# Splitting the first item's row gather over two PSUM banks, and reordering the router ranking and gate transposes around it

A Trainium2 kernel in raw Bass, reviewed for correctness before it was run.

## The reference

~~~python
import math
import jax
import jax.numpy as jnp
from jax import lax
import numpy as np
D_MODEL = 1024
BATCH = 1
SEQ = 256
DEPTH = 1
D_MIX = D_MODEL
CONV_WIDTH = D_MIX // 2
CONV_GROUPS = 8
CONV_K = 3
GLA_WIDTH = D_MIX - CONV_WIDTH
GLA_HEADS = 4
GLA_DV = GLA_WIDTH // GLA_HEADS
GLA_DK = GLA_DV // 2
GLA_RANK = 16
GLA_NORMALIZER = 16.0
GLA_CHUNK = 64
N_EXPERTS = 32
TOP_K = 4
D_FF = D_MODEL
SWIGLU_LIMIT = 7.0
SWIGLU_ALPHA = 1.702
MOE_BLOCK = 256
RMS_EPS = 1e-5
D_IN = 3 * CONV_WIDTH + 2 * GLA_HEADS * GLA_DK + 2 * GLA_WIDTH + GLA_RANK
kernel_name = "hybrid_conv_gla_moe_block"
def rmsnorm(x, g):
    xf = x.astype(jnp.float32)
    y = xf * lax.rsqrt(jnp.mean(xf * xf, axis=-1, keepdims=True) + RMS_EPS)
    return (y * g.astype(jnp.float32)).astype(x.dtype)
def gla_chunked(q, k, v, log_a):
    bsz, nh, s, dk = q.shape
    dv = v.shape[-1]
    n = s // GLA_CHUNK
    q = q.reshape(bsz, nh, n, GLA_CHUNK, dk)
    k = k.reshape(bsz, nh, n, GLA_CHUNK, dk)
    v = v.reshape(bsz, nh, n, GLA_CHUNK, dv)
    b = jnp.cumsum(log_a.reshape(bsz, nh, n, GLA_CHUNK, dk), axis=3)
    b_last = b[..., -1:, :]
    q_dec = q * jnp.exp(b)
    k_dec = k * jnp.exp(-b)
    mask = jnp.tril(jnp.ones((GLA_CHUNK, GLA_CHUNK), dtype=bool))
    scores = jnp.where(mask, jnp.einsum('bhncd,bhnjd->bhncj', q_dec, k_dec), 0.0)
    o_intra = jnp.einsum('bhncj,bhnjv->bhncv', scores, v)
    kv = jnp.einsum('bhncd,bhncv->bhndv', k * jnp.exp(b_last - b), v)
    decay = jnp.exp(b_last[..., 0, :])
    def step(state, inp):
        dec, kv_n = inp
        return dec[..., None] * state + kv_n, state
    init = jnp.zeros((bsz, nh, dk, dv), q.dtype)
    _, s_before = lax.scan(step, init, (jnp.moveaxis(decay, 2, 0), jnp.moveaxis(kv, 2, 0)))
    s_before = jnp.moveaxis(s_before, 0, 2)
    o_inter = jnp.einsum('bhncd,bhndv->bhncv', q_dec, s_before)
    return (o_intra + o_inter).reshape(bsz, nh, s, dv)
def hybrid_mixer(h, w_in, conv_w, w_gk_up, b_gk_up, gla_norm_g, w_out):
    bsz, s, _ = h.shape
    sizes = [CONV_WIDTH, CONV_WIDTH, CONV_WIDTH, GLA_HEADS * GLA_DK, GLA_HEADS * GLA_DK,
             GLA_WIDTH, GLA_WIDTH, GLA_RANK]
    splits = [int(v) for v in np.cumsum(sizes)[:-1]]
    proj = h @ w_in
    u_h, gate_b, gate_c, q, k, v, g_out, gk_low = jnp.split(proj, splits, axis=-1)
    u = gate_c * u_h
    u_pad = jnp.pad(u, ((0, 0), (CONV_K - 1, 0), (0, 0)))
    conv = conv_w[0] * u_pad[:, 0:s]
    for i in range(1, CONV_K):
        conv = conv + conv_w[i] * u_pad[:, i:i + s]
    y_conv = gate_b * conv
    gk = gk_low @ w_gk_up + b_gk_up
    log_a = jax.nn.log_sigmoid(gk.astype(jnp.float32)) / GLA_NORMALIZER
    def heads(t, d):
        return t.astype(jnp.float32).reshape(bsz, s, GLA_HEADS, d).transpose(0, 2, 1, 3)
    o = gla_chunked(heads(q, GLA_DK) * (GLA_DK ** -0.5), heads(k, GLA_DK),
                    heads(v, GLA_DV), heads(log_a, GLA_DK))
    o = rmsnorm(o, gla_norm_g)
    o = o.transpose(0, 2, 1, 3).reshape(bsz, s, GLA_WIDTH).astype(h.dtype)
    y_gla = o * jax.nn.silu(g_out)
    return jnp.concatenate([y_conv, y_gla], axis=-1) @ w_out
def moe(h, w_router, b_router, w_gate_up, b_gate_up, w_down, b_down):
    bsz, s, d = h.shape
    t = bsz * s
    xf = h.reshape(t, d)
    logits = (xf @ w_router + b_router).astype(jnp.float32)
    top_v, top_i = lax.top_k(logits, TOP_K)
    gates = jax.nn.softmax(top_v, axis=-1).astype(h.dtype)
    tk = t * TOP_K
    e_flat = top_i.reshape(tk).astype(jnp.int32)
    tok_flat = jnp.repeat(jnp.arange(t, dtype=jnp.int32), TOP_K)
    gate_flat = gates.reshape(tk)
    counts = jnp.zeros((N_EXPERTS,), jnp.int32).at[e_flat].add(1)
    padded = ((counts + MOE_BLOCK - 1) // MOE_BLOCK) * MOE_BLOCK
    pad_end = jnp.cumsum(padded)
    pad_start = pad_end - padded
    grp_start = jnp.cumsum(counts) - counts
    order = jnp.argsort(e_flat, stable=True)
    e_sorted = e_flat[order]
    dest = pad_start[e_sorted] + (jnp.arange(tk, dtype=jnp.int32) - grp_start[e_sorted])
    n_rows = (-(-tk // MOE_BLOCK)) * MOE_BLOCK + N_EXPERTS * MOE_BLOCK
    n_blocks = n_rows // MOE_BLOCK
    row_tok = jnp.full((n_rows,), t, jnp.int32).at[dest].set(tok_flat[order])
    row_gate = jnp.zeros((n_rows,), h.dtype).at[dest].set(gate_flat[order])
    block_expert = jnp.minimum(
        jnp.searchsorted(pad_end, jnp.arange(n_blocks, dtype=jnp.int32) * MOE_BLOCK, side='right'),
        N_EXPERTS - 1).astype(jnp.int32)
    x_pad = jnp.concatenate([xf, jnp.zeros((1, d), xf.dtype)], axis=0)
    x_blocks = x_pad[row_tok].reshape(n_blocks, MOE_BLOCK, d)
    def expert_block(args):
        xb, eid = args
        gu = xb @ w_gate_up[eid] + b_gate_up[eid]
        gate = jnp.minimum(gu[:, :D_FF], SWIGLU_LIMIT)
        up = jnp.clip(gu[:, D_FF:], -SWIGLU_LIMIT, SWIGLU_LIMIT)
        glu = gate * jax.nn.sigmoid(gate * SWIGLU_ALPHA)
        return ((up + 1.0) * glu) @ w_down[eid] + b_down[eid]
    out = lax.map(expert_block, (x_blocks, block_expert)).reshape(n_rows, d)
    y = jnp.zeros((t + 1, d), h.dtype).at[row_tok].add(out * row_gate[:, None])[:t]
    return y.reshape(bsz, s, d)
def setup_inputs(seed: int = 0) -> dict:
    key = jax.random.key(seed)
    ks = jax.random.split(key, 17)
    f32 = jnp.float32
    def nrm(k, shape, scale):
        return jax.random.normal(k, shape, f32) * scale
    return {
        "x": nrm(ks[0], (BATCH, SEQ, D_MODEL), 1.0),
        "norm_mix_g": 1.0 + nrm(ks[1], (DEPTH, D_MODEL), 0.02),
        "w_in": nrm(ks[2], (DEPTH, D_MODEL, D_IN), D_MODEL ** -0.5),
        "conv_w": nrm(ks[3], (DEPTH, CONV_K, CONV_WIDTH), CONV_K ** -0.5),
        "w_gk_up": nrm(ks[4], (DEPTH, GLA_RANK, GLA_HEADS * GLA_DK), GLA_RANK ** -0.5),
        "b_gk_up": nrm(ks[5], (DEPTH, GLA_HEADS * GLA_DK), 0.1),
        "gla_norm_g": 1.0 + nrm(ks[6], (DEPTH, GLA_DV), 0.02),
        "w_out": nrm(ks[7], (DEPTH, D_MIX, D_MODEL), D_MIX ** -0.5),
        "norm_ffn_g": 1.0 + nrm(ks[8], (DEPTH, D_MODEL), 0.02),
        "w_router": nrm(ks[9], (DEPTH, D_MODEL, N_EXPERTS), D_MODEL ** -0.5),
        "b_router": nrm(ks[10], (DEPTH, N_EXPERTS), 0.01),
        "w_gate_up": nrm(ks[11], (DEPTH, N_EXPERTS, D_MODEL, 2 * D_FF), D_MODEL ** -0.5),
        "b_gate_up": nrm(ks[12], (DEPTH, N_EXPERTS, 2 * D_FF), 0.02),
        "w_down": nrm(ks[13], (DEPTH, N_EXPERTS, D_FF, D_MODEL), D_FF ** -0.5),
        "b_down": nrm(ks[14], (DEPTH, N_EXPERTS, D_MODEL), 0.02),
        "norm_final_g": 1.0 + nrm(ks[15], (D_MODEL,), 0.02),
    }
def reference(x, norm_mix_g, w_in, conv_w, w_gk_up, b_gk_up, gla_norm_g, w_out,
              norm_ffn_g, w_router, b_router, w_gate_up, b_gate_up, w_down, b_down,
              norm_final_g):
    for l in range(DEPTH):
        h = rmsnorm(x, norm_mix_g[l])
        x = x + hybrid_mixer(h, w_in[l], conv_w[l], w_gk_up[l], b_gk_up[l],
                             gla_norm_g[l], w_out[l])
        h = rmsnorm(x, norm_ffn_g[l])
        x = x + moe(h, w_router[l], b_router[l], w_gate_up[l], b_gate_up[l],
                    w_down[l], b_down[l])
    return rmsnorm(x, norm_final_g)
_drawn_inputs = setup_inputs
def setup_inputs(seed=0):
    import zlib
    import numpy as np
    out = dict(_drawn_inputs(seed))
    spreads = {}
    factors = {'gla_norm_g': 3.248,
     'b_router': 2.917,
     'b_gate_up': 6.225,
     'b_down': 7.204,
     'norm_final_g': 2.868}
    for name, (base, spread) in spreads.items():
        noise = np.random.default_rng([zlib.crc32(name.encode()), seed]).standard_normal(out[name].shape)
        drawn = base * np.exp(spread * noise) if base else spread * noise
        out[name] = jnp.asarray(drawn.astype(out[name].dtype))
    for name, factor in factors.items():
        out[name] = (out[name] * factor).astype(out[name].dtype)
    return out
~~~

## The kernel before

This version passed the check below.

Parts that the change does not touch are left out, as marked.

~~~python
import numpy as np
import concourse.bass as bass
from concourse import mybir
from contextlib import ExitStack
P = 128
D = 1024
T = 256
TT = T // P
KT = D // P
CONV = 512
CT = CONV // P
TAPS = 3
HEADS = 4
DK = 64
DV = 128
PAIRS = HEADS // 2
CH = 64
NCH = T // CH
RANK = 16
QUAD = 32
NORMALIZER = 16.0
E = 32
TOP = 4
F = 1024
LIMIT = 7.0
ALPHA = 1.702
EPS = 1e-5
SLOTS = 64
BLOCKS = T // SLOTS
EXTRA = T * TOP // SLOTS
TABLE = E + 2 * EXTRA
SPLITS = P // E
assert SPLITS == 4
COL_BGK, COL_GLA, COL_CONV, COL_FFN = 0, 2, 3, 3 + TAPS * CT
NCOLS = COL_FFN + KT
FIRST_KS = ((0, 1), (1, 2), (2, 4), (4, KT))
GPAD = 64
CHUNK = 4096
SLOT_BYTES = 4 * CHUNK
RING = 12
BIG = 3.0e38
MIX_CHUNKS = 8
MIX_SLOTS = 6
QK, VV, GG, UU, CC, BB, WO = range(7)
BLOCKED = (GG, UU, CC, BB)
PRODUCTS, SUMS, PARTS, QUADS = 7, 4, 4, 4
FIRST, SECOND = PRODUCTS * len(BLOCKED), PRODUCTS * (len(BLOCKED) + 1)
ITEM_CHUNKS = 6
HALF = 512
FREE = 11
ORDER = (FREE, 2, 3, 4, 5, 6, 7, 8, 9, 0, 1, 10)
IN_PARTS = {10: 2, 12: 4, 13: 2, 14: 2, 15: 2, 16: 2, 17: 2}
QUARTER = 256
BY_K = CHUNK // KT
HALVES = (0, 4 * BY_K, 8 * BY_K)
PIECES = {(E - 1, 3): HALVES, (E - 2, 4): HALVES, (E - 2, 5): HALVES,
          (E - 1, 4): (0, 2 * BY_K, 4 * BY_K, 8 * BY_K), (E - 1, 5): (0, 2 * BY_K, 6 * BY_K, 8 * BY_K)}
LAST = (E - 1) * ITEM_CHUNKS
SPARE = [ORDER[(LAST + ITEM_CHUNKS + j) % RING] for j in range(RING - ITEM_CHUNKS)]
DMA_SCRATCH = 1024
LOW = DMA_SCRATCH + 544
KEPT = 31168
# ... lines 63 to 69 left out
LOAD_ORDER = load_order()
PLACE_IN_ORDER = {item_chunk: g for g, item_chunk in enumerate(LOAD_ORDER)}
def place_in_order(it, j):
    return PLACE_IN_ORDER[it, j] if isinstance(it, int) else LAST + j
LOOP_FROM, LOOP_TO = 6, E - 4
PAIRED = range(LOOP_FROM, LOOP_TO)
COUNT_AT, FILL_AT, SUMS_AT, ROWS_AT = 4, 5, 4, (4, 5)
# ... lines 77 to 98 left out
LOADS = loads_by_chunk()
# ... lines 100 to 109 left out
def build(nc, x, x_cols, cols_in, w_qk, w_in, w_gk_down, w_gk_up, w_out, w_router, b_router, w_expert, b_gate_up, w_down_last, b_down, norm_final_g, out):
# ... lines 111 to 113 left out
    ALU = mybir.AluOpType
    ACT = mybir.ActivationFunctionType
    AX = mybir.AxisListType
# ... lines 117 to 120 left out
    with ctx:
        def sem(name):
            return ctx.enter_context(nc.semaphore(name))
# ... lines 124 to 200 left out
        slot1x = at("slot1x", [P, BLOCKS, P], slot_at(SPARE[0]) + 12288)
        act_last = at("act_last", [P, F // P, SLOTS], slot_at(SPARE[0]) + 14336)
        x_t_last = at("x_t_last", [P, KT, SLOTS], slot_at(SPARE[1]))
        p_t_last = at("p_t_last", [P, T], slot_at(SPARE[1]) + 2048)
        def act_of(it):
# ... lines 206 to 210 left out
        bank = [ctx.enter_context(nc.psum_tensor(f"bank{i}", [P, 512], f32)) for i in range(4)]
        y2 = [ctx.enter_context(nc.psum_tensor(f"y{t}", [P, 2, HALF], f32)) for t in range(TT)]
# ... lines 213 to 284 left out
        s_le = sem("logits_exp")
        s_cho = sem("chosen_ready")
        s_rk = sem("ranked")
        s_cnt = sem("counted")
        s_more = sem("more_ready")
        s_pref = sem("prefix_ready")
        s_hot = sem("hot_ready")
        s_tab = sem("table_summed")
        s_items = sem("items_ready")
        s_table = sem("table_ready")
        s_gt = sem("gates_transposed")
        s_gtk = sem("gates_t_ready")
        s_p0 = sem("first_p_row_ready")
        s_p = sem("p_row_ready")
        s_xg = sem("x_gathered")
        s_xr_a = sem("first_x_row_half_ready")
        s_xT_a = sem("first_x_half_turned")
        s_xt_a = sem("first_x_t_half_ready")
        s_xr = sem("x_row_ready")
        s_xT = sem("x_turned")
        s_xt = sem("x_t_ready")
        s_pt = sem("p_transposed")
        s_ptk = sem("p_t_ready")
        s_guk = sem("gate_up_kept")
        s_gu = sem("gate_up_transposed")
        s_gur = sem("gate_up_biased")
        s_gl = sem("gate_limited")
        s_ul = sem("up_limited")
        s_um = sem("up_times_gate")
        s_sig = sem("sigmoid_ready")
        s_av = sem("activation_ready")
# ... lines 316 to 336 left out
        PROJ = [(QK, 0), (QK, 1), ("gk", 0), (VV, 0), (VV, 1)]
        TURN_BANK = ((0, 3), (5, 6))
# ... lines 339 to 343 left out
            return chunk_view(BLOCKED[c], KT)[:, 4 * half:4 * half + 4, 2 * P * m:2 * P * (m + 1)]
        def h_block(half, t):
            return h_t[:, 4 * half:4 * half + 4, t * P:(t + 1) * P]
        def out_block(n, m, half):
            k = slice(0, CT) if half else slice(CT, KT)
            return ring[mix_slot(WO + n)][:, :].rearrange("p (q k c) -> p q k c", q=2, k=KT)[:, m, k, :]
        def y_block(half, t):
            k = slice(0, CT) if half else slice(CT, KT)
            return y_t[:, k, t * P:(t + 1) * P]
        def quad_of(x, m, t):
            return x[:, 2 * m:2 * m + 2, t * P:(t + 1) * P]
        out_a, out_b, out_c, out_d = ([bank[i][:, 0:2 * P] for i in banks] for banks in ((5, 1), (6, 4), (7, 7), (4, 2)))
        acc_a, acc_b, acc_c, acc_d = (bank[i][:, 0:2 * P].rearrange("p (a t) -> p a t", a=2) for i in (1, 2, 3, 0))
        def weights(it, j):
            return ring[expert_slot(it, j)][:, :].rearrange("p (k a n) -> p k a n", k=4, a=2)
        block = ctx.enter_context(nc.Block())
        @block.sync
        def _(sp):
            for i, (k0, k1) in enumerate(FIRST_KS):
                c = slice(GPAD + k0 * T if i else 0, GPAD + k1 * T)
                src = x_cols[P * c.start:P * c.stop].rearrange("(p n) -> p n", p=P)
                sp.dma_start(g_h[:, c], src).then_inc(s_xc[i], 16)
            sp.dma_start(wgk[:, :, :], w_gk_down.rearrange("p (k r) -> p k r", k=KT)).then_inc(s_small, 16)
            sp.dma_start(wgu[:, :, :], w_gk_up.rearrange("r (a p) -> r a p", p=P)).then_inc(s_small, 16)
            for t in range(TT):
                sp.dma_start(xs[:, t, :], x_v[:, t, :]).then_inc(s_x[t], 16)
            for c in range(1, MIX_CHUNKS):
                if c == MIX_SLOTS:
                    sp.dma_start(ring[FREE][:, :], w_expert[0, 0][:, 0:CHUNK]).then_inc(s_slot[FREE], 16)
                if c >= MIX_SLOTS:
                    sp.wait_ge(s_pj, PROJ.index((c - MIX_SLOTS, 1)) + 1)
# ... lines 375 to 464 left out
            sp.wait_ge(s_fin, 1)
            sp.dma_start(out_v[:, 0, HALF:D], y_out[:, 0, HALF:D]).then_inc(s_out, 16)
            sp.wait_ge(s_fin1, 1)
            sp.dma_start(out_v[:, 0, 0:HALF], y_out[:, 0, 0:HALF]).then_inc(s_out, 16)
            sp.wait_ge(s_fin, 2)
            sp.wait_ge(s_fin1, 2)
            sp.dma_start(out_v[:, 1, 0:HALF], y_out[:, 1, 0:HALF]).then_inc(s_out, 16)
            sp.wait_ge(s_fin, 3)
            sp.wait_ge(s_fin1, 3)
            sp.dma_start(out_v[:, 1, HALF:D], y_out[:, 1, HALF:D]).then_inc(s_out, 16)
            sp.wait_ge(s_out, 16 * 4)
        @block.gpsimd
        def _(pool):
# ... lines 478 to 497 left out
            link(pool.iota(slot1[:, :], pattern=[[0, 2], [1, SLOTS]], base=1,
                           channel_multiplier=0, allow_small_or_imprecise_dtypes=True))
            link(pool.iota(block_c[:, :], pattern=[[SLOTS, BLOCKS - 1]], base=SLOTS,
                           channel_multiplier=0, allow_small_or_imprecise_dtypes=True))
            link(pool.iota(boff_c[:, :], pattern=[[P, BLOCKS - 1]], base=P,
# ... lines 503 to 514 left out
            pool.wait_ge(s_used, LAST + ITEM_CHUNKS - RING + 1)
            pool.iota(slot1x[:, :, :], pattern=[[SLOTS, BLOCKS], [0, 2], [1, SLOTS]], base=1,
                      channel_multiplier=0, allow_small_or_imprecise_dtypes=True).then_inc(s_slot1x, 1)
            link(pool.memset(minus_half[:, :], -0.5))
# ... lines 519 to 523 left out
        def _(act_e):
            act_e.preload_act_table_set("natural_log_exp_and_others")
            for i, (k0, k1) in enumerate(FIRST_KS):
                c = slice(k0 * HALF, k1 * HALF)
                src = w_qk[P * c.start:P * c.stop].rearrange("(p n) -> p n", p=P)
                act_e.dma_start(ring[mix_slot(QK)][:, c], src).then_inc(s_qk[i], 16)
            act_e.dma_start(cols[:, :], cols_in).then_inc(s_cols, 16)
            act_e.wait_ge(s_const, 1)
            def square_sum(t, junk):
                act_e.activation(junk, xs[:, t, :], ACT.Square, accum_out=ss[:, t:t + 1]).then_inc(s_ss, 1)
            roots = [0]
            def rsqrt(t, total, plus):
# ... lines 536 to 565 left out
            def keep_part(c, p, product, src):
                act_e.wait_ge(s_prod, PRODUCTS * c + product)
                act_e.copy(parts_of[:, p, :, :], src).then_inc(s_part, 1)
            def keep_parts(c):
                act_e.wait_ge(s_quad, QUADS * c)
# ... lines 571 to 593 left out
            def keep_x2(turned, t, k0, k1, src_bank):
                act_e.wait_ge(s_tr, turned)
                c0 = k0 % 4 * P
                act_e.copy(h2[:, t, k0:k1, :],
                           src_bank[:, c0:c0 + (k1 - k0) * P].rearrange("p (a t) -> p a t", t=P)).then_inc(s_trA, 1)
            squares_done = [TT]
            def square_part(i, t, c0, c1):
                act_e.wait_ge(s_ss, squares_done[0])
                act_e.activation(bank[0][:, 0:c1 - c0], xs[:, t, c0:c1], ACT.Square, accum_out=ss3[:, i:i + 1]).then_inc(s_ss, 1)
                squares_done[0] += 1
            keep_x2(1, 0, 0, 4, bank[0])
# ... lines 605 to 613 left out
            keep_x2(3, 0, 4, 8, bank[3])
            keep_x2(4, 1, 0, 4, bank[5])
            act_e.wait_ge(s_x2, 8)
            square_part(3, 1, 768, 1024)
            act_e.wait_ge(s_parts, 1)
            act_e.copy(parts_sb[:, :], bank[4][:, P:2 * P]).then_inc(s_partk, 1)
            keep_x2(5, 1, 6, 8, bank[6])
            act_e.wait_ge(s_x2, 9)
            square_part(4, 1, 512, 768)
            act_e.wait_ge(s_rest, 2)
            act_e.wait_ge(s_ss, TT + 5)
            rsqrt(1, ss3[:, 4:5], rest[:, 2:3])
            act_e.wait_ge(s_lgk, 1)
            act_e.activation(ex[:, :, :], ex[:, :, :], ACT.Exp).then_inc(s_le, 1)
            for f in range(2):
                act_e.wait_ge(s_xg, 1)
                act_e.copy(x_row[:, f * 256:(f + 1) * 256], bank[3][:, f * 256:(f + 1) * 256]).then_inc((s_xr_a, s_xr)[f], 1)
            act_e.preload_act_table_set("sigmoid_and_others")
            def keep_gathered(it):
                act_e.wait_ge(s_xg, it + 1)
                act_e.copy(x_row[:, :], bank[3][:, :]).then_inc(s_xr, 1)
            def keep_p_t(it):
                act_e.wait_ge(s_pt, it + 1)
                act_e.copy(p_t_of(it)[:, :], bank[3][:, 0:T]).then_inc(s_ptk, 1)
            def keep_gate_up(it, h):
                act_e.wait_ge(s_used, used_after(it, 2 * h + 1))
                act_e.copy(gu_sb[:, h, :], bank[h][:, :]).then_inc(s_guk, 1)
            def sigmoid(it, h):
                act_e.wait_ge(s_gl, it * 2 + (h + 1))
                act_e.activation(act_of(it)[:, 4 * h:4 * h + 4, :], gu_b[:, 0, :, :], ACT.Sigmoid, scale=ALPHA).then_inc(s_sig, 1)
            def keep_z(it):
                act_e.wait_ge(s_dn, it + 1)
                act_e.copy(z[:, :], bank[0][:, :]).then_inc(s_z, 1)
            def evacuate(it, following):
                keep_p_t(it)
# ... lines 649 to 671 left out
            def squares(h, t, done, junk):
                c = slice(h * QUARTER, (h + 1) * QUARTER)
                act_e.activation(junk, y2[t][:, :, c], ACT.Square,
                                 accum_out=ssh[:, h, t:t + 1]).then_inc(done, 1)
            def last_item():
                act_e.preload_act_table_set("natural_log_exp_and_others")
                act_e.wait_ge(s_dnl, 1)
                act_e.copy(z[:, 0:QUARTER], bank[1][:, 0:QUARTER]).then_inc(s_zl, 1)
                act_e.wait_ge(s_yl, 2)
                squares(0, 0, s_sq, gu_sb[:, 0, :])
                act_e.wait_ge(s_xg2, 1)
                squares(0, 1, s_sq, x_t[:, :, :])
                act_e.wait_ge(s_dn, E)
                act_e.copy(z[:, QUARTER:HALF], bank[0][:, 0:QUARTER]).then_inc(s_z, 1)
            for it in range(LOOP_FROM):
                evacuate(it, it + 1)
# ... lines 688 to 712 left out
            act_e.wait_ge(s_pow, 1)
            scale(0, 0, HALF)
            act_e.wait_ge(s_pow, 2)
            scale(1, 0, QUARTER)
            scale(1, HALF, HALF + QUARTER)
        @block.vector
        def _(dve):
# ... lines 720 to 750 left out
            def twice(row):
                return row[:, :].rearrange("p (a t) -> p a t", a=1).broadcast_to([P, 2, T])
            def keep_scaled(n):
                what, i = PROJ[n]
# ... lines 755 to 895 left out
            dve.tensor_tensor(wr_g[:, :, :], wr[:, :, :],
                              cols[:, COL_FFN:COL_FFN + KT].rearrange("p (k a) -> p k a", a=1).broadcast_to([P, KT, E]),
                              ALU.mult).then_inc(s_wr, 1)
            dve.tensor_reduce(ident4[:, :], ident[:, :].rearrange("p (c e) -> p e c", c=SPLITS), AX.X, ALU.add).then_inc(s_id4, 1)
            dve.wait_ge(s_slot[mix_slot(WO)], 16)
            for n, done in enumerate((s_wsum, s_wsum2)):
# ... lines 902 to 944 left out
            def add_product(n, m, t, src):
                c = slice(HALF * n + 2 * P * m, HALF * n + 2 * P * (m + 1))
                dve.tensor_tensor(xs[:, t, c], xs[:, t, c], src[n], ALU.add).then_inc((s_xo, s_x2)[n], 1)
            dve.wait_ge(s_prod, FIRST + 1)
            add_product(0, 0, 0, out_a)
# ... lines 950 to 1000 left out
            def rank_and_place(t):
                dve.wait_ge(s_rk, t + 1)
                link(dve.scalar_tensor_tensor(out=rank1[:, t, :], in0=bank[5][:, t * E:(t + 1) * E], scalar=1.0,
                                              in1=chosen[:, t, :], op0=ALU.add, op1=ALU.mult))
                dve.tensor_scalar(p_row[:, t, :], slot1[:, 0:SLOTS], rank1[:, t, 0:1], rstd[:, t:t + 1],
                                  ALU.is_equal, ALU.mult).then_inc(s_p0, 1)
            dve.memset(four[:, :, TOP:8], BIG)
# ... lines 1008 to 1033 left out
            rank_and_place(1)
            link(dve.tensor_tensor(ex[:, :, :], lg[:, :, :], lmax[:, :, 0:1].broadcast_to([P, TT, E]), ALU.subtract))
            dve.sem_inc(s_lgk, 1)
            dve.wait_ge(s_le, 1)
            link(dve.tensor_tensor(ex[:, :, :], ex[:, :, :], chosen[:, :, :], ALU.mult))
            link(dve.tensor_reduce(ngt[:, :], ex[:, :, :], AX.X, ALU.add))
            link(dve.reciprocal(ngt[:, :], ngt[:, :]))
            dve.tensor_tensor(gates[:, :, :], ex[:, :, :],
                              ngt[:, :].rearrange("p (t a) -> p t a", a=1).broadcast_to([P, TT, E]), ALU.mult).then_inc(s_gtk, 1)
            dve.wait_ge(s_gtk, 1)
            def place_rows(e, slots):
                for t in range(TT):
                    dve.tensor_scalar(p_row[:, t, :], slots, rank1[:, t, ds(e, 1)], rstd[:, t:t + 1],
                                      ALU.is_equal, ALU.mult)
            def place_gates(e, slots2):
                for t in range(TT):
                    ins = dve.tensor_scalar(p_gate[:, t, :], slots2, rank1[:, t, ds(e, 1)],
                                            gates[:, t, ds(e, 1)], ALU.is_equal, ALU.mult)
                ins.then_inc(s_p, 1)
            def keep_turned(it):
                dve.wait_ge(s_xT, it + 1)
                g = cols[:, COL_FFN:COL_FFN + KT].rearrange("p (a f s) -> p a f s", a=2, s=1)
                dve.tensor_tensor(x_t_of(it)[:, :, :].rearrange("p (a f) s -> p a f s", a=2),
                                  bank[3][:, :].rearrange("p (f a s) -> p a f s", f=4, a=2),
                                  g.broadcast_to([P, 2, 4, SLOTS]), ALU.mult).then_inc(s_xt, 1)
            dve.tensor_copy(gates4[:, :, :, :], gates[:, :, :].rearrange("p t (a e) -> p t a e", a=1)
                            .broadcast_to([P, TT, SPLITS, E])).then_inc(s_gtk, 1)
            for i in range(2):
                dve.wait_ge((s_xT_a, s_xT)[i], 1)
                f = slice(2 * i, 2 * i + 2)
                dve.tensor_tensor(x_t[:, :, :].rearrange("p (a f) s -> p a f s", a=2)[:, :, f, :],
                                  bank[(2, 4)[i]][:, 0:256].rearrange("p (f a s) -> p a f s", f=2, a=2),
                                  cols[:, COL_FFN:COL_FFN + KT].rearrange("p (a f s) -> p a f s", a=2, s=1)[:, :, f, :]
                                  .broadcast_to([P, 2, 2, SLOTS]), ALU.mult).then_inc((s_xt_a, s_xt)[i], 1)
            place_gates(0, slot1[:, :])
            dve.wait_ge(s_gt, 1)
            dve.tensor_copy(gates_t[:, :, :], bank[6][:, 0:T].rearrange("e (t p) -> e t p", t=TT)).then_inc(s_gtk, 1)
            dve.wait_ge(s_cnt, 1)
            link(dve.tensor_copy(cnt[:, :], bank[7][0:E, 256:257]))
            dve.tensor_scalar(more[:, :], block_c[:, :], cnt[:, 0:1], None, ALU.is_lt).then_inc(s_more, 1)
            dve.wait_ge(s_bias, 16)
            def place_extras():
                dve.wait_ge(s_pref, 1)
                link(dve.tensor_reduce(n_f[0:1, 0:1], bank[3][0:1, 64:64 + BLOCKS - 1], AX.X, ALU.add))
                dve.tensor_scalar(n_items[0:1, 0:1], n_f[0:1, 0:1], float(E), None, ALU.add).then_inc(s_items, 1)
                link(dve.tensor_copy(place[:, :], bank[3][0:E, 0:BLOCKS - 1]))
                tot = BLOCKS - 1
                for b in range(1, BLOCKS - 1):
                    for a in range(b):
                        link(dve.tensor_tensor(place[:, b:b + 1], place[:, b:b + 1], bank[3][0:E, tot + a:tot + a + 1], ALU.add))
# ... lines 1084 to 1093 left out
            def activate_half(it, e, h):
# ... lines 1095 to 1097 left out
                dve.tensor_tensor(gu_b[:, :, :, :],
                                  bank[2][:, :].rearrange("p (f a s) -> p a f s", a=2, f=4),
                                  bias_t[:, :, 4 * h:4 * h + 4, ds(e, 1)]
                                  .broadcast_to([P, 2, 4, SLOTS]), ALU.add).then_inc(s_gur, 1)
                dve.wait_ge(s_gur, it * 2 + (h + 1))
                dve.tensor_scalar(gu_b[:, 0, :, :], gu_b[:, 0, :, :], LIMIT, None, ALU.min).then_inc(s_gl, 1)
# ... lines 1104 to 1112 left out
            def place_next(it):
                dve.wait_ge(s_pt, it + 1)
                place_rows(it + 1, slot1[:, 0:SLOTS])
                place_gates(it + 1, slot1[:, :])
            def activate(it):
# ... lines 1118 to 1125 left out
            def activate_last_two():
                a, b = E - 2, E - 1
                place_next(a)
                for h in range(2):
                    dve.wait_ge(s_gb, h + 1)
                    dve.tensor_copy(g_bc[:, h * HALF:(h + 1) * HALF], bank[3][:, :]).then_inc(s_gbk, 1)
                activate_half(a, a, 0)
                keep_turned(b)
# ... lines 1134 to 1136 left out
            def times_g(h, t, done):
                def part(x):
                    return x.rearrange("p (a n) -> p a n", a=2)[:, :, h * QUARTER:(h + 1) * QUARTER]
                dve.tensor_tensor(part(y_out[:, t, :]), y2[t][:, :, h * QUARTER:(h + 1) * QUARTER], part(g_bc[:, :]),
                                  ALU.mult).then_inc(done, 1)
            for it in range(LOOP_FROM):
# ... lines 1143 to 1152 left out
            with dve.If(n > E):
                dve.wait_ge(s_slot1x, 1)
                with dve.Fori(E, n) as it:
# ... lines 1156 to 1158 left out
                    dve.wait_ge(s_pt, it)
                    place_rows(e, s1[:, ds(b, SLOTS)])
                    place_gates(e, s1[:, ds(b, P)])
                    keep_turned(it)
# ... lines 1163 to 1179 left out
            dve.wait_ge(s_pow, 1)
            dve.tensor_scalar(y_out[:, 0, HALF:D], y_out[:, 0, HALF:D], rstd[:, 0:1], None, ALU.mult).then_inc(s_fin, 1)
            dve.wait_ge(s_pow, 2)
            for nn in range(2):
                c0 = nn * HALF + QUARTER
                dve.scalar_tensor_tensor(out=y_out[:, 1, c0:c0 + QUARTER], in0=y2[1][:, nn, QUARTER:HALF], scalar=rstd[:, 1:2],
                                         in1=g_bc[:, c0:c0 + QUARTER], op0=ALU.mult, op1=ALU.mult).then_inc(s_fin, 1)
        @block.tensor
        def _(pe):
# ... lines 1189 to 1320 left out
            for b in range(2):
                for a in range(PAIRS):
                    for t in range(TT):
                        h = 2 * a + b
                        c0 = a * T + t * P
                        mm(bank[(7, 4)[b]][:, c0:c0 + P], v_row[:, t, h * DV:(h + 1) * DV], sc[:, t, h, :],
                           start=a == 0 and t == 0, stop=False, skip_group_check=True)
            for a in range(PAIRS):
                for n in range(1, NCH):
                    for b in range(2):
                        r = slice(DK * b, DK * (b + 1))
                        c0 = a * T + n * CH
                        ins = mm(bank[(7, 4)[b]][:, c0:c0 + CH], state[r, n - 1, a, b, :], q_dec[r, a, n * CH:(n + 1) * CH],
                                 start=False, stop=a == 1 and n == NCH - 1, skip_group_check=True)
                        if a == 1 and n == NCH - 1:
                            ins.then_inc(s_o, 1)
# ... lines 1337 to 1342 left out
            pe.wait_ge(s_ygla, 2)
            def idle(n):
                for _ in range(n):
                    mm(bank[1][:, 0:P], ones[:, :], before[:, :], start=True, stop=True)
            def multiply_rows(acc, y, w, first, last, ks=range(CT)):
                for k in ks:
                    ins = mm(acc, y[:, k, :], w[:, k, :], start=first and k == 0, stop=last and k == CT - 1, skip_group_check=True)
                if CT - 1 in ks:
                    ins.then_inc(s_prod, 1)
# ... lines 1352 to 1371 left out
            def transpose_x(t, k0, k1):
                for k in range(k0, k1):
                    ins = nc.tensor.transpose(bank[TURN_BANK[t][k // 4]][:, k % 4 * P:(k % 4 + 1) * P],
                                              xs[:, t, k * P:(k + 1) * P], ident[:, :])
                ins.then_inc(s_tr, 1)
            def logits(ks, first=False, last=False):
                dst = bank[2][:, 0:P].rearrange("p (a e) -> p a e", a=SPLITS)
                for k in ks:
                    ins = mm(dst, h2[:, 1, k, :], wr_g[:, k, :].rearrange("p (a e) -> p a e", a=1).broadcast_to([P, SPLITS, E]),
                             start=first and k == ks[0], stop=last and k == ks[-1])
                if last:
                    ins.then_inc(s_lg, 1)
            def logits_in_parts():
                for i in range(KT // SPLITS):
                    for c in range(SPLITS):
                        k = i * SPLITS + c
                        ins = mm(bank[4][c * E:(c + 1) * E, P:2 * P], wr_g[:, k, :], h2[:, 0, k, :],
                                 start=i == 0, stop=i == KT // SPLITS - 1)
                ins.then_inc(s_parts, 1)
            def sum_parts():
                pe.wait_ge(s_partk, 1)
                mm(bank[4][:, 0:E], parts_sb[:, :], ident4[:, :], start=True, stop=True).then_inc(s_lg, 1)
            def gather(ts=range(TT)):
                for t in ts:
                    for a in range(2):
                        ins = mm(bank[3][a * SLOTS:(a + 1) * SLOTS, :], p_row[:, t, :], xs[:, t, a * HALF:(a + 1) * HALF],
                                 start=t == 0, stop=t == TT - 1)
                if TT - 1 in ts:
                    ins.then_inc(s_xg, 1)
            out_project_blocked()
            pe.wait_ge(s_slot[mix_slot(WO + 1)], 16 * 2)
            multiply_rows(out_a[1], y_block(0, 0), out_block(1, 0, 0), True, False)
            pe.wait_ge(s_wsum2, 2)
            multiply_rows(out_d[1], h_block(0, 1), out_block(1, 1, 0), True, False)
            pe.wait_ge(s_xo, 8)
            transpose_x(0, 0, 4)
            pe.wait_ge(s_wsum2, 3)
            pe.wait_ge(s_x2, 1)
            multiply_rows(out_a[1], y_sums[:, 1, :, :], out_block(1, 0, 0), False, True)
            multiply_rows(out_b[1], y_block(1, 0), out_block(1, 0, 1), True, True)
            pe.wait_ge(s_x2, 2)
            multiply_rows(out_d[1], h_block(1, 1), out_block(1, 1, 1), False, True)
            pe.wait_ge(s_x2, 6)
            transpose_x(0, 4, 6)
# ... lines 1416 to 1421 left out
            pe.wait_ge(s_wr, 1)
            pe.wait_ge(s_trA, 2)
            logits_in_parts()
            pe.wait_ge(s_wsum2, 4)
            pe.wait_ge(s_x2, 8)
            multiply_rows(out_c[1], y_block(1, 1), out_block(1, 0, 1), False, True, range(2))
            transpose_x(1, 6, 8)
            pe.wait_ge(s_id4, 1)
            sum_parts()
            multiply_rows(out_c[1], y_block(1, 1), out_block(1, 0, 1), False, True, range(2, CT))
            pe.wait_ge(s_trA, 3)
            logits(range(0, 2), first=True)
            pe.wait_ge(s_x2, 9)
            pe.wait_ge(s_trA, 4)
            transpose_x(1, 4, 6)
            logits(range(2, 4))
            logits(range(6, 8))
            pe.wait_ge(s_const, 3)
            pe.wait_ge(s_cho, 1)
            mm(bank[5][:, 0:E], before[:, :], chosen[:, 0, :], start=True, stop=True).then_inc(s_rk, 1)
            pe.wait_ge(s_trD, 1)
            logits(range(4, 6), last=True)
            pe.wait_ge(s_p0, 1)
            mm(bank[5][:, E:2 * E], ones[:, :], chosen[:, 0, :], start=True, stop=False)
            gather([0])
            pe.wait_ge(s_cho, 2)
            mm(bank[5][:, E:2 * E], before[:, :], chosen[:, 1, :], start=False, stop=True).then_inc(s_rk, 1)
            for t in range(TT):
                ins = mm(bank[7][0:E, 256:257], chosen[:, t, :], ones[:, 0:1], start=t == 0, stop=t == TT - 1)
            ins.then_inc(s_cnt, 1)
            idle(1)
            pe.wait_ge(s_p0, 2)
            gather([1])
            idle(2)
            nb = BLOCKS - 1
            def turn_gathered(it):
                pe.wait_ge(s_xr, it + 1)
                for f in range(4):
                    ins = nc.tensor.transpose(bank[3][:, f * P:(f + 1) * P], x_row[:, f * P:(f + 1) * P], ident[:, :])
                ins.then_inc(s_xT, 1)
            def turn_first():
                for i in range(2):
                    pe.wait_ge((s_xr_a, s_xr)[i], 1)
                    for f in range(2 * i, 2 * i + 2):
                        ins = nc.tensor.transpose(bank[(2, 4)[i]][:, f % 2 * P:(f % 2 + 1) * P], x_row[:, f * P:(f + 1) * P], ident[:, :])
                    ins.then_inc((s_xT_a, s_xT)[i], 1)
                    idle(1 - i)
                pe.wait_ge(s_gtk, 2)
                for t in range(TT):
                    ins = nc.tensor.transpose(bank[6][:, t * P:(t + 1) * P],
                                              gates4[:, t, :, :].rearrange("p a e -> p (a e)"), ident[:, :])
                ins.then_inc(s_gt, 1)
            turn_first()
            def count_extras():
                pe.wait_ge(s_more, 1)
                mm(bank[3][0:E, 0:nb], before[0:E, 0:E], more[:, :], start=True, stop=True)
                mm(bank[3][0:E, nb:2 * nb], ones[0:E, 0:E], more[:, :], start=True, stop=True)
                mm(bank[3][0:1, 64:64 + nb], ones[0:E, 0:1], more[:, :], start=True, stop=True).then_inc(s_pref, 1)
            def fill_table():
                pe.wait_ge(s_hot, 1)
                for a in range(2):
                    for b in range(nb):
# ... lines 1484 to 1487 left out
            def start_sums():
                pe.wait_ge(s_gtk, 3)
                pe.wait_ge(s_bdn, 16)
                for t in range(TT):
                    for nn in range(2):
                        i = 2 * t + nn
                        mm(y_ps[t][nn][:, :], gates_t[i * E:(i + 1) * E, t, :], bdn[i * E:(i + 1) * E, :],
                           start=False, stop=False, skip_group_check=True, tile_position=(i * E, 0))
            def gate_up(it, j, ks):
                h = j // 2
# ... lines 1498 to 1501 left out
                for kk in ks:
# ... lines 1503 to 1507 left out
                    for a in range(2):
                        ins = mm(bank[h][a * SLOTS:(a + 1) * SLOTS, :], x_t_of(it)[:, k, :], w[:, kk, a, :],
                                 start=k == 0, stop=k == KT - 1)
                    if isinstance(it, int) and it == 0 and j == 0 and kk < 3:
# ... lines 1512 to 1516 left out
            def down(it, j, ks):
# ... lines 1518 to 1521 left out
                for kk in ks:
# ... lines 1523 to 1525 left out
                    for a in range(2):
                        ins = mm(bank[0][a * SLOTS:(a + 1) * SLOTS, :], act_of(it)[:, k, :], w[:, kk, a, :],
                                 start=k == 0, stop=k == KT - 1)
                    if isinstance(it, int) and it == 0 and kk == 1:
# ... lines 1530 to 1549 left out
            def gather_next(it):
                pe.wait_ge(s_p, number(it) + 2)
                pe.wait_ge(s_ptk, number(it) + 1)
                gather()
            def scatter(it):
                pe.wait_ge(s_z, number(it) + 1)
                first = isinstance(it, int) and it == 0
                if first:
                    pe.wait_ge(s_gtk, 3)
                    pe.wait_ge(s_more, 1)
                for t in range(TT):
                    for nn in range(2):
                        r = slice(nn * SLOTS, (nn + 1) * SLOTS)
                        mm(y_ps[t][nn][:, :], p_t_of(it)[r, t * P:(t + 1) * P], z[r, :],
                           start=first, stop=False, skip_group_check=True).then_inc(s_y, 1)
            def products(it, following):
                known = it if isinstance(it, int) else None
                if known == 0:
                    pe.wait_ge(s_xt_a, 1)
                else:
                    pe.wait_ge(s_xt, number(it) + 1)
                gate_up(it, 0, range(4))
                turn_gates(it)
                gate_up(it, 1, range(4))
                if known == COUNT_AT:
                    pe.wait_ge(s_ptk, known + 1)
                    count_extras()
                if known == FILL_AT:
                    pe.wait_ge(s_ptk, known + 1)
                    fill_table()
                gate_up(it, 2, range(0, 2))
                if known == SUMS_AT:
                    start_sums()
                turn(it, 0)
                gate_up(it, 2, range(2, 4))
                gate_up(it, 3, range(4))
                pe.wait_ge(s_av, number(it) * 2 + 1)
                down(it, 4, range(0, 2))
                turn(it, 1)
                down(it, 4, range(2, 4))
                if known == COUNT_AT:
                    pe.wait_ge(s_hot, 1)
                if known == FILL_AT:
                    pe.wait_ge(s_table, 1)
                if following is not None:
# ... lines 1595 to 1599 left out
                scatter(it)
                if known in ROWS_AT:
                    t = ROWS_AT.index(known)
                    for nn in range(2):
                        mm(y_ps[t][nn][:, :], ident[:, :], xs[:, t, nn * HALF:(nn + 1) * HALF],
                           start=False, stop=False, skip_group_check=True)
            def broadcast_g(h):
                for k in range(4 * h, 4 * h + 4):
                    ins = mm(bank[3][:, k % 4 * P:(k % 4 + 1) * P], ident[0:KT, k:k + 1].broadcast_to([KT, P]), g8[:, :],
                             start=True, stop=True)
                ins.then_inc(s_gb, 1)
            def down_half(h, ks):
                w = ring[expert_slot(E - 1, 4 + h)][:, :].rearrange("p (k a n) -> p k a n", k=KT, a=2)
                for k in ks:
                    if k * BY_K in PIECES[E - 1, 4 + h]:
                        pe.wait_ge(s_piece[E - 1, 4 + h][PIECES[E - 1, 4 + h].index(k * BY_K)], 16)
                    for a in range(2):
                        ins = mm(bank[1 - h][a * SLOTS:(a + 1) * SLOTS, 0:QUARTER], act_last[:, k, :], w[:, k, a, :],
                                 start=k == 0, stop=k == KT - 1)
                return ins
            def scatter_half(h, done):
                for t in range(TT):
                    for nn in range(2):
                        r = slice(nn * SLOTS, (nn + 1) * SLOTS)
                        c = slice(h * QUARTER, (h + 1) * QUARTER)
                        mm(y_ps[t][nn][:, c], p_t_last[r, t * P:(t + 1) * P], z[r, c],
                           start=False, stop=False, skip_group_check=True).then_inc(done, 1)
            def products_last_two():
                a, b = E - 2, E - 1
# ... lines 1629 to 1685 left out
            with pe.If(n > E):
                with pe.Fori(E, n) as it:
                    pe.wait_ge(s_p, it + 1)
                    pe.wait_ge(s_ptk, it)
                    gather()
                    turn_gathered(it)
                    products(it, None)
_INS = ["x", "x_cols", "cols", "w_qk", "w_in", "w_gk_down", "w_gk_up", "w_out", "w_router", "b_router", "w_expert", "b_gate_up",
# ... lines 1694 to 1725 left out
def kernel(**inputs):
# ... lines 1727 to 1733 left out
    for name in _INS:
        a = _np.ascontiguousarray(inputs[name])
        arrays[f"in_{name}"] = a
        args.append(nc.dram_tensor(f"in_{name}", a.shape, _mybir.dt.from_np(a.dtype), kind="ExternalInput").ap())
    args.append(nc.dram_tensor("out", (1, T, D), _mybir.dt.float32, kind="ExternalOutput").ap())
# ... lines 1739 to 1742 left out
~~~

## The change

The change shortens the serial path from the router to the first expert's matmuls. The first gather is done in two 256-column halves in banks 3 and 4, so ScalarE can copy the first half while TensorE still computes the second. The first tile's rank product is issued ahead of two groups of logits, and the replicated-gates copy and its transposes move behind the first item's gathered rows and first weight chunk. Filler matmuls that the new order no longer needs are dropped.

~~~diff
--- before.py
+++ after.py
@@ -296,8 +296,9 @@
         s_gtk = sem("gates_t_ready")
         s_p0 = sem("first_p_row_ready")
         s_p = sem("p_row_ready")
         s_xg = sem("x_gathered")
+        s_xg_a = sem("first_rows_half_gathered")
         s_xr_a = sem("first_x_row_half_ready")
         s_xT_a = sem("first_x_half_turned")
         s_xt_a = sem("first_x_t_half_ready")
         s_xr = sem("x_row_ready")
@@ -355,8 +356,9 @@
         out_a, out_b, out_c, out_d = ([bank[i][:, 0:2 * P] for i in banks] for banks in ((5, 1), (6, 4), (7, 7), (4, 2)))
         acc_a, acc_b, acc_c, acc_d = (bank[i][:, 0:2 * P].rearrange("p (a t) -> p a t", a=2) for i in (1, 2, 3, 0))
         def weights(it, j):
             return ring[expert_slot(it, j)][:, :].rearrange("p (k a n) -> p k a n", k=4, a=2)
+        FIRST_ROWS = (3, 4)
         block = ctx.enter_context(nc.Block())
         @block.sync
         def _(sp):
             for i, (k0, k1) in enumerate(FIRST_KS):
@@ -625,10 +627,10 @@
             rsqrt(1, ss3[:, 4:5], rest[:, 2:3])
             act_e.wait_ge(s_lgk, 1)
             act_e.activation(ex[:, :, :], ex[:, :, :], ACT.Exp).then_inc(s_le, 1)
             for f in range(2):
-                act_e.wait_ge(s_xg, 1)
-                act_e.copy(x_row[:, f * 256:(f + 1) * 256], bank[3][:, f * 256:(f + 1) * 256]).then_inc((s_xr_a, s_xr)[f], 1)
+                act_e.wait_ge((s_xg_a, s_xg)[f], 1)
+                act_e.copy(x_row[:, f * 256:(f + 1) * 256], bank[FIRST_ROWS[f]][:, f * 256:(f + 1) * 256]).then_inc((s_xr_a, s_xr)[f], 1)
             act_e.preload_act_table_set("sigmoid_and_others")
             def keep_gathered(it):
                 act_e.wait_ge(s_xg, it + 1)
                 act_e.copy(x_row[:, :], bank[3][:, :]).then_inc(s_xr, 1)
@@ -1055,17 +1057,17 @@
                 g = cols[:, COL_FFN:COL_FFN + KT].rearrange("p (a f s) -> p a f s", a=2, s=1)
                 dve.tensor_tensor(x_t_of(it)[:, :, :].rearrange("p (a f) s -> p a f s", a=2),
                                   bank[3][:, :].rearrange("p (f a s) -> p a f s", f=4, a=2),
                                   g.broadcast_to([P, 2, 4, SLOTS]), ALU.mult).then_inc(s_xt, 1)
-            dve.tensor_copy(gates4[:, :, :, :], gates[:, :, :].rearrange("p t (a e) -> p t a e", a=1)
-                            .broadcast_to([P, TT, SPLITS, E])).then_inc(s_gtk, 1)
             for i in range(2):
                 dve.wait_ge((s_xT_a, s_xT)[i], 1)
                 f = slice(2 * i, 2 * i + 2)
                 dve.tensor_tensor(x_t[:, :, :].rearrange("p (a f) s -> p a f s", a=2)[:, :, f, :],
                                   bank[(2, 4)[i]][:, 0:256].rearrange("p (f a s) -> p a f s", f=2, a=2),
                                   cols[:, COL_FFN:COL_FFN + KT].rearrange("p (a f s) -> p a f s", a=2, s=1)[:, :, f, :]
                                   .broadcast_to([P, 2, 2, SLOTS]), ALU.mult).then_inc((s_xt_a, s_xt)[i], 1)
+            dve.tensor_copy(gates4[:, :, :, :], gates[:, :, :].rearrange("p t (a e) -> p t a e", a=1)
+                            .broadcast_to([P, TT, SPLITS, E])).then_inc(s_gtk, 1)
             place_gates(0, slot1[:, :])
             dve.wait_ge(s_gt, 1)
             dve.tensor_copy(gates_t[:, :, :], bank[6][:, 0:T].rearrange("e (t p) -> e t p", t=TT)).then_inc(s_gtk, 1)
             dve.wait_ge(s_cnt, 1)
@@ -1390,15 +1392,23 @@
                 ins.then_inc(s_parts, 1)
             def sum_parts():
                 pe.wait_ge(s_partk, 1)
                 mm(bank[4][:, 0:E], parts_sb[:, :], ident4[:, :], start=True, stop=True).then_inc(s_lg, 1)
-            def gather(ts=range(TT)):
-                for t in ts:
+            def gather():
+                for t in range(TT):
                     for a in range(2):
                         ins = mm(bank[3][a * SLOTS:(a + 1) * SLOTS, :], p_row[:, t, :], xs[:, t, a * HALF:(a + 1) * HALF],
                                  start=t == 0, stop=t == TT - 1)
-                if TT - 1 in ts:
-                    ins.then_inc(s_xg, 1)
+                ins.then_inc(s_xg, 1)
+            def gather_first(t):
+                for f in range(2):
+                    for a in range(2):
+                        c = slice(f * QUARTER, (f + 1) * QUARTER)
+                        ins = mm(bank[FIRST_ROWS[f]][a * SLOTS:(a + 1) * SLOTS, c], p_row[:, t, :],
+                                 xs[:, t, a * HALF + f * QUARTER:a * HALF + (f + 1) * QUARTER],
+                                 start=t == 0, stop=t == TT - 1, skip_group_check=True)
+                    if t == TT - 1:
+                        ins.then_inc((s_xg_a, s_xg)[f], 1)
             out_project_blocked()
             pe.wait_ge(s_slot[mix_slot(WO + 1)], 16 * 2)
             multiply_rows(out_a[1], y_block(0, 0), out_block(1, 0, 0), True, False)
             pe.wait_ge(s_wsum2, 2)
@@ -1433,27 +1443,26 @@
             logits(range(0, 2), first=True)
             pe.wait_ge(s_x2, 9)
             pe.wait_ge(s_trA, 4)
             transpose_x(1, 4, 6)
-            logits(range(2, 4))
-            logits(range(6, 8))
             pe.wait_ge(s_const, 3)
             pe.wait_ge(s_cho, 1)
             mm(bank[5][:, 0:E], before[:, :], chosen[:, 0, :], start=True, stop=True).then_inc(s_rk, 1)
+            logits(range(2, 4))
+            logits(range(6, 8))
             pe.wait_ge(s_trD, 1)
             logits(range(4, 6), last=True)
             pe.wait_ge(s_p0, 1)
             mm(bank[5][:, E:2 * E], ones[:, :], chosen[:, 0, :], start=True, stop=False)
-            gather([0])
+            gather_first(0)
             pe.wait_ge(s_cho, 2)
             mm(bank[5][:, E:2 * E], before[:, :], chosen[:, 1, :], start=False, stop=True).then_inc(s_rk, 1)
             for t in range(TT):
                 ins = mm(bank[7][0:E, 256:257], chosen[:, t, :], ones[:, 0:1], start=t == 0, stop=t == TT - 1)
             ins.then_inc(s_cnt, 1)
             idle(1)
             pe.wait_ge(s_p0, 2)
-            gather([1])
-            idle(2)
+            gather_first(1)
             nb = BLOCKS - 1
             def turn_gathered(it):
                 pe.wait_ge(s_xr, it + 1)
                 for f in range(4):
@@ -1464,9 +1473,9 @@
                     pe.wait_ge((s_xr_a, s_xr)[i], 1)
                     for f in range(2 * i, 2 * i + 2):
                         ins = nc.tensor.transpose(bank[(2, 4)[i]][:, f % 2 * P:(f % 2 + 1) * P], x_row[:, f * P:(f + 1) * P], ident[:, :])
                     ins.then_inc((s_xT_a, s_xT)[i], 1)
-                    idle(1 - i)
+            def turn_gates4():
                 pe.wait_ge(s_gtk, 2)
                 for t in range(TT):
                     ins = nc.tensor.transpose(bank[6][:, t * P:(t + 1) * P],
                                               gates4[:, t, :, :].rearrange("p a e -> p (a e)"), ident[:, :])
@@ -1568,8 +1577,10 @@
                     pe.wait_ge(s_xt_a, 1)
                 else:
                     pe.wait_ge(s_xt, number(it) + 1)
                 gate_up(it, 0, range(4))
+                if known == 0:
+                    turn_gates4()
                 turn_gates(it)
                 gate_up(it, 1, range(4))
                 if known == COUNT_AT:
                     pe.wait_ge(s_ptk, known + 1)
~~~

## The check

The check is the build for the chip, then a run in the instruction-level simulator with its race detector on. The run must end, and the outputs must be finite and agree with the reference within bounds. The ways it can end:

A. it passes
B. a data race: two accesses to the same memory (SBUF, PSUM or DRAM) that nothing orders, a PSUM bank conflict among them
C. a semaphore race: a wait that different increments can meet, or an increment or clear that is not ordered with a wait and can change what the wait sees
D. deadlock or hang: instructions wait on each other for ever, whether the build finds the cycle, the simulator stops, or the run times out
E. NaN or inf turns up in an output or on the way
F. wrong values: finite, but they differ from the reference by more than the check allows
G. a read of memory that was never written or still holds another tile's data, or an access out of bounds
H. the build refuses the kernel: no space, an operand or instruction that the hardware rules do not allow, or a check of the builder such as low-precision accumulation
I. the chip stops the program with an error

## The review, before the run

**Bank 4, new home of the second gathered half (riskiest).** `gather_first` writes `bank[4][..., 256:512]`.
- Its last earlier users are `logits_in_parts` (columns 128:256) and `sum_parts` (columns 0:32).
- ScalarE's `parts_sb` copy is ordered by `pe.wait_ge(s_partk, 1)`.
- VectorE's read of the first tile's logits must precede `chosen[:, 0, :]`. That precedes `s_cho` 1, `s_rk` 1 and `s_p0` 1, and TensorE waits `s_p0` 1 before `gather_first(0)`. The read itself is in omitted lines. `ex` is later built from `lg`, so a second PSUM read looks unlikely.
- The next writer is `turn_first` with i=1, in columns 0:256. It waits `s_xr` 1, which ScalarE raises after copying the bank 4 half.

**Accumulation bits.** With t=0, `start` clears bank 3 or bank 4 on quadrants 0–1 (a=0) and 2–3 (a=1). The t=1 pass has no `start`. Between the passes TensorE writes only banks 5, 7 and 1, so no other clear touches the open sums. The halves sit in different banks, so one half's clear cannot erase the other's bits.

**Bank 3.** Both a-blocks of f=0 finish before `s_xg_a`. ScalarE then reads bank 3 while TensorE writes bank 4, so there is no conflict. The next write to bank 3 is the gates turn of item 0, after TensorE has passed `s_xr_a` and `s_xr`.

**Indices.** Half f of block a takes `xs[:, t, a*512 + f*256 : a*512 + (f+1)*256]` into columns `f*256:(f+1)*256`. That equals the old layout of `x_row`. All 128 partitions of each half are written before the read.

**Counts.** `s_xg_a` gets one increment and has one wait of 1. `s_xg` still gets exactly one for item 0, so `keep_gathered(it)` waiting `it + 1` stays right. `s_gtk` is still raised 1, 2, 3 by VectorE alone, in the order gates, `gates4`, `gates_t`.

**Rank before logits.** Only `logits(range(2, 4))` and `logits(range(6, 8))` move behind `s_cho` 1, and neither signals anything. `transpose_x(1, 4, 6)` still precedes the wait, so VectorE's path to `chosen[:, 0, :]` needs nothing newly delayed. The bank 5 data was read out before `s_trA` 3. The open logits group is in bank 2.

**Deadlock around `turn_gates4`.** VectorE now does both `x_t` halves, `gates4`, `place_gates(0, ...)`, then waits `s_gt`. TensorE does `turn_first`, `gate_up(0, 0, ...)`, then waits `s_gtk` 2. The first chunk needs only `x_t` and its weights; the weights are requested during the mixer phase into `ring[FREE]`. `turn_gates` needs the first `s_p`, which VectorE raises before it waits `s_gt`. No cycle appears.

**Bank 6.** Its readers finished at `s_trA` 4 and `s_trD` 1. The first scatter still waits `s_gtk` 3 and `s_more` 1, covering VectorE's reads of banks 6 and 7. Both come before `activate(0)` on VectorE, so the scatter can be reached.

**Lifetime of `gates4`.** It is now read after item 0's first chunk rather than before. A buffer sharing its bytes and guarded only by the first `s_used` would become a hazard. Three of the visible later writers come after the turn:
- `gu_sb` waits `used_after(0, 1)`;
- `p_t` waits `s_pt`;
- `gu_b` follows VectorE's own `s_gt` wait.

DMA guards are partly omitted. This lifetime is the place that deserves the least trust.

**Other checks found safe.**
- `p_row` is rewritten only after `s_pt` 1, behind the gather in TensorE order.
- The removed `idle` calls wrote only scratch in bank 1, which `gate_up` restarts with `start`.
- `gather()` is called without arguments at every visible site.
- The change takes one more semaphore, `s_xg_a`, from the 256 on the core, of which some are reserved.
- Numerics: the same products are summed in the same order over t.

Chances: A 88%, B 5%, C 1%, D 2%, E 0.5%, F 1%, G 1%, H 1%, I 0.5%.

Forecast: A

## The result

The version passed the check.

## An earlier try

An earlier version of this change gave wrong values:

~~~text
output 0 (1, 256, 1024): relative error 3.378e-01 (under 2e-2 is asked for); farthest at (0, 240, 654): 0.6790254712104797 for 6.256947994232178
~~~

From that version to this one:

~~~diff
--- before.py
+++ after.py
@@ -351,19 +351,19 @@
         def y_block(half, t):
             k = slice(0, CT) if half else slice(CT, KT)
             return y_t[:, k, t * P:(t + 1) * P]
         def quad_of(x, m, t):
             return x[:, 2 * m:2 * m + 2, t * P:(t + 1) * P]
         out_a, out_b, out_c, out_d = ([bank[i][:, 0:2 * P] for i in banks] for banks in ((5, 1), (6, 4), (7, 7), (4, 2)))
         acc_a, acc_b, acc_c, acc_d = (bank[i][:, 0:2 * P].rearrange("p (a t) -> p a t", a=2) for i in (1, 2, 3, 0))
         def weights(it, j):
             return ring[expert_slot(it, j)][:, :].rearrange("p (k a n) -> p k a n", k=4, a=2)
-        FIRST_ROWS = (3, 5)
+        FIRST_ROWS = (3, 4)
         block = ctx.enter_context(nc.Block())
         @block.sync
         def _(sp):
             for i, (k0, k1) in enumerate(FIRST_KS):
                 c = slice(GPAD + k0 * T if i else 0, GPAD + k1 * T)
                 src = x_cols[P * c.start:P * c.stop].rearrange("(p n) -> p n", p=P)
                 sp.dma_start(g_h[:, c], src).then_inc(s_xc[i], 16)
             sp.dma_start(wgk[:, :, :], w_gk_down.rearrange("p (k r) -> p k r", k=KT)).then_inc(s_small, 16)
             sp.dma_start(wgu[:, :, :], w_gk_up.rearrange("r (a p) -> r a p", p=P)).then_inc(s_small, 16)
~~~

## Which parts matter

Each of these was run through the same check:

- the change without its part at lines 629 to 1060 (from `act_e.wait_ge(s_xg, 1)`) of the kernel before: failed with a data race ("RaceCondition: Single-core race (core 0) / WRITE(gates4_63) without proper synchronization with prior op WRITE(gates4_63) which is DVE instruction #176, but this WRITE is only synchronized with DVE instructions through #175. / Prior Instruction I-1261 : DVE TensorCopy wait:S[gates_t_ready]>=1 out=[dt.float32@gates4_63_set:[[256, 128], [1, 256]]] in=[dt.float32@gates_74_set:[[64, 128], [32, 2], [0, 4], [1, 32]]]  update:S[gates_t_ready]++1")

## Why

**Bank 4 instead of bank 5.** The earlier try decides this place. Its shown difference is one constant, `FIRST_ROWS = (3, 5)`, and it gave a relative error of 3.378e-01.

The code explains that failure with the PSUM written-bits:

1. `mm(bank[5][:, E:2 * E], ones[:, :], chosen[:, 0, :], start=True, stop=False)` opens a sum in columns 32:64 of bank 5. It holds the per-expert counts of the first token tile.
2. `gather_first(0)` runs while that sum is open. With bank 5 as its second bank it writes only columns 256:512. Its `start=t == 0` still clears the bits of the whole bank: on quadrants 0–1 for a=0 and 2–3 for a=1. No column is shared, but every bit of the open sum goes.
3. `mm(bank[5][:, E:2 * E], before[:, :], chosen[:, 1, :], start=False, stop=True)` then finds clear bits and overwrites. The first tile's counts are lost.

Ranks in the second tile then start again from zero, so its tokens claim slots that the first tile already holds. The farthest error is at token 240, which lies in the second tile (128 to 255). That fits, although collided slots can damage both tiles. The mechanism is read from the code; no run printed the ranks.

**Why bank 4 is free.** Its last group is closed by `sum_parts`, which carries `start=True, stop=True`. The chain from that result to `s_cho` lies in omitted lines; from there it goes through `s_rk` to `pe.wait_ge(s_p0, 1)`, ahead of `gather_first(0)`. Between the two gather passes TensorE writes banks 5, 7 and 1 only, so the gather's own sums in banks 3 and 4 survive until t=1 adds to them.

**Why two banks.** With both halves in bank 3, the t=0 `start` of f=1 would clear the bits of f=0, and the t=1 pass would overwrite the first tile's share of the f=0 half. Not run.

**Two semaphores.** `(s_xg_a, s_xg)[f]` is raised by the a=1 matmul of each half and waited for by ScalarE with the same index. A copy of the second half that waited only for `s_xg_a` could read bank 4 during its t=1 writes. Not run. `s_xg` still rises once for the first item, so `act_e.wait_ge(s_xg, it + 1)` keeps its count.

**The moved copy into `gates4`.** The run with a part left out needs care. Lines 629 to 1060 hold the ScalarE edit and the removal of the old `dve.tensor_copy(gates4...`. The re-insertion lies after line 1060 and stays. That version therefore copies into `gates4` twice on VectorE.

The detector reports exactly this: a write against the earlier TensorCopy, synchronized only through the instruction before it. The waits of the two `x_t` halves between the copies do not help, because TensorE had not yet waited for `s_gtk` 2. The run shows that the two edits of the move belong together. It says nothing on the ScalarE edit, whose old form would read columns 256:512 of bank 3, which `gather_first` does not write.

**Order around `turn_gates4`.** VectorE does the two halves of `x_t`, then `gates4`, then `place_gates`, then waits for `s_gt`. TensorE does `turn_first`, the first `gate_up`, then waits for `s_gtk` 2. Nothing VectorE needs before `gates4` comes after that wait, so there is no cycle.

**Not settled.** The lifetime of the bytes under `gates4` rests on the passing run, since the address map is left out. No run isolates the earlier rank product or the removed `idle` calls, and no timing is shown.

## On a chip

No run on a chip is shown. The PSUM skill page says that a wrong clear of written-bits raises no error on silicon and that collisions are judged by bank and quadrant, so the separation of banks 3, 4 and 5 must hold there too. Whether the new order is faster rests on nothing shown.

## The review in hindsight

The forecast was right. What decided it was the list of bank 4's earlier users, each closed before `pe.wait_ge(s_p0, 1)`, together with the check that the gather's own sums stay intact between its two passes.

There is one gap. For the gather's `start` the review tested clears in one direction only: "so no other clear touches the open sums". Its list of bank 4's earlier users bears on the other direction, but it did not ask outright whether the `start` of `gather_first(0)` clears someone else's open sum. Such a sum exists at that point, in columns 32:64 of bank 5, opened one line earlier with `stop=False`. That sum is safe because `FIRST_ROWS` does not name bank 5, and the earlier try with 5 failed. The review named bank 5 as written between the passes but did not say that its group was open across `gather_first(0)`.

The place it trusted least, the lifetime of `gates4`, was clean in the passing run.

## What to carry to other kernels

When a matmul group moves to another PSUM bank, list every group still open in that bank at its first `start`, whatever columns those groups use. Check both directions: which sums the new `start` clears, and which later `start` clears the new sums. When a run leaves out part of a change, work out which lines remain before reading its failure, because half of a moved instruction can leave it in the kernel twice.
